# A change to a kernel

A Trainium2 kernel in raw Bass. Each change is traced through the code before it is run; then its result is given, and at the end why.

## The inputs

From the reference program:

~~~python
D_MODEL = 1024
BATCH = 1
SEQ = 1024
DEPTH = 1
DEC_BATCH = 8
DEC_SEQ = 8
PAST_LEN = 2048
PAGE_SIZE = 128
N_HEADS = 8
HEAD_DIM = 64
ATT_WIDTH = N_HEADS * HEAD_DIM
IDX_HEADS = 8
IDX_DIM = 64
TOPK_MAX = 256
Q_BLOCK = 128
HG_HEADS = 4
HG_DK = 128
HG_DV = 128
HG_QK_WIDTH = HG_HEADS * HG_DK
HG_WIDTH = HG_HEADS * HG_DV
HG_CHUNK = 64
PLE_DIM = 256
RMS_EPS = 1e-6
IN_SPLITS = (ATT_WIDTH, ATT_WIDTH, ATT_WIDTH, ATT_WIDTH, IDX_HEADS * IDX_DIM, IDX_DIM, IDX_HEADS, HG_QK_WIDTH, HG_QK_WIDTH, HG_WIDTH, HG_WIDTH, D_MODEL, D_MODEL)
N_IN = sum(IN_SPLITS)
kernel_name = "hybrid_dsa_hgrn2_gated_merge_step"
_drawn_inputs = setup_inputs
def setup_inputs(seed: int = 0) -> dict:
    key = jax.random.key(seed)
    ks = jax.random.split(key, 24)
    n_pages = PAST_LEN // PAGE_SIZE
    n_used = DEC_BATCH * n_pages
    n_phys = n_used + n_used // 4
    def nrm(k, shape, scale):
        return jax.random.normal(k, shape, jnp.float32) * scale
    perm = jax.random.permutation(ks[0], n_phys)
    page_table = perm[:n_used].reshape(DEC_BATCH, n_pages).astype(jnp.int32)
    lb_noise = nrm(ks[1], (DEPTH + 1, HG_QK_WIDTH), 0.3)
    hgrn_lb_logits = lb_noise.at[DEPTH].add(1.0)
    return {
        "x_prompt": nrm(ks[2], (BATCH, SEQ, D_MODEL), 1.0),
        "x_sample": nrm(ks[3], (DEC_BATCH, DEC_SEQ, D_MODEL), 1.0),
        "p_prompt": nrm(ks[4], (DEPTH, BATCH, SEQ, PLE_DIM), 1.0),
        "p_sample": nrm(ks[5], (DEPTH, DEC_BATCH, DEC_SEQ, PLE_DIM), 1.0),
        "cache_k": nrm(ks[6], (DEPTH, n_phys, PAGE_SIZE, N_HEADS, HEAD_DIM), 1.0),
        "cache_v": nrm(ks[7], (DEPTH, n_phys, PAGE_SIZE, N_HEADS, HEAD_DIM), 1.0),
        "cache_kidx": nrm(ks[8], (DEPTH, n_phys, PAGE_SIZE, IDX_DIM), 1.0),
        "state_hgrn": nrm(ks[9], (DEPTH, DEC_BATCH, HG_HEADS, HG_DK, HG_DV), 0.5),
        "page_table": page_table,
        "g_pre": 1.0 + nrm(ks[10], (DEPTH, D_MODEL), 0.05),
        "g_post": 1.0 + nrm(ks[11], (DEPTH, D_MODEL), 0.05),
        "w_in": nrm(ks[12], (DEPTH, D_MODEL, N_IN), D_MODEL ** -0.5),
        "hgrn_lb_logits": hgrn_lb_logits,
        "hgrn_norm_g": 1.0 + nrm(ks[13], (DEPTH, HG_DV), 0.05),
        "w_branch_a": nrm(ks[14], (DEPTH, ATT_WIDTH, D_MODEL), ATT_WIDTH ** -0.5),
        "w_branch_b": nrm(ks[15], (DEPTH, HG_WIDTH, D_MODEL), HG_WIDTH ** -0.5),
        "w_out": nrm(ks[16], (DEPTH, D_MODEL, D_MODEL), D_MODEL ** -0.5),
        "w_ple_gate": nrm(ks[17], (DEPTH, D_MODEL, D_MODEL), D_MODEL ** -0.5),
        "w_ple_proj": nrm(ks[18], (DEPTH, PLE_DIM, D_MODEL), PLE_DIM ** -0.5),
    }
def setup_inputs(seed=0):
    import zlib
    import numpy as np
    out = dict(_drawn_inputs(seed))
    spreads = {}
    factors = {}
    for name, (base, spread) in spreads.items():
        noise = np.random.default_rng([zlib.crc32(name.encode()), seed]).standard_normal(out[name].shape)
        drawn = base * np.exp(spread * noise) if base else spread * noise
        out[name] = jnp.asarray(drawn.astype(out[name].dtype))
    for name, factor in factors.items():
        out[name] = (out[name] * factor).astype(out[name].dtype)
    return out
~~~

## The kernel

This version passes the check below. Parts that the changes do not touch are left out, as marked.

~~~python
import concourse.bass as bass
from concourse import mybir
from contextlib import ExitStack
fp32 = mybir.dt.float32
bf16 = mybir.dt.bfloat16
f32r = mybir.dt.float32r
i32 = mybir.dt.int32
u8 = mybir.dt.uint8
ALU = mybir.AluOpType
ACT = mybir.ActivationFunctionType
AX = mybir.AxisListType
P = 128
D = 1024
KD = D // P
SEQ, BS, TS = 1024, 8, 8
NS = BS * TS
NT = SEQ + NS
QT = SEQ // P
TILES = QT + 1
H, HD = 8, 64
AW = H * HD
HP = AW // P
TOPK = 256
FIRST_SEL = TOPK // P
HH = 4
# ... lines 26 to 32 left out
WC = 256
NW = 2
TC = 384
LEVELS = 7
O_Q, O_K, O_V, O_GA, O_QI, O_KI = 0, 512, 1024, 1536, 2048, 2560
O_WI, O_HQ, O_HF, O_HV, O_HG, O_MA, O_MB = 2624, 2632, 3144, 3656, 4168, 4680, 5704
KIW = O_HQ - O_KI
def rows_of(i):
    return P if i < QT else NS
def hybrid_layer(nc, x_p, x_s, p_p, p_s, ck, cv, cki, st, pt, g_pre, g_post, w_in, lbl, hg_g, w_a, w_b, w_o,
                 w_pg, w_pp, y_p, y_s, k_p, v_p, ki_p, s_p, k_s, v_s, ki_s, s_s):
    with ExitStack() as ctx:
# ... lines 45 to 59 left out
        ident = take(128)
        identb = take(64).bitcast(bf16)
# ... lines 62 to 73 left out
        lb = take(HH)
        omlb = take(HH)
# ... lines 76 to 78 left out
        stat = take(5)
# ... lines 80 to 85 left out
        HN = top[0]
        hnT = take(KD * NT).rearrange("p (k t) -> p k t", k=KD)
        hn_lo = rounded("hn_lo", HN, KD, NT)
        Y = top[0]
        hn_hi = rounded("hn_hi", Y, KD, NT)
# ... lines 91 to 95 left out
        W0 = top[0]
        wbuf = [take(KD * WC).rearrange("p (k n) -> p k n", k=KD) for _ in range(NW)]
        Z = top[0]
        moff = [P * i * (i + 1) // 2 for i in range(QT + 1)]
        def at(start):
            place = [start]
            def here(words):
                a = place[0]
                place[0] += words
                return place_at(a, words)
            return here
# ... lines 107 to 124 left out
        NGB = 3
        xm = at(Z)
        gb = [xm(NT) for _ in range(NGB)]
        zt = [xm(NT) for _ in range(2)]
        ZM = Z + 5 * NT
        mb_p = xm(moff[QT] // 2).bitcast(bf16)
# ... lines 131 to 147 left out
        qT = at(Z)(HP * NT).rearrange("p (k t) -> p k t", k=HP)
        attT = qT
        assert HP * NT <= 5 * NT
        xq = at(ZS)
        KT = xq(HP * NT).rearrange("p (k t) -> p k t", k=HP)
        VN = xq(TILES * AW).rearrange("p (i n) -> p i n", i=TILES)
        KN = VN
        xe = at(YW)
        NPP = 3
# ... lines 157 to 170 left out
        outm = xf(P)
        smx, (snm, srs, sri) = xf(8), [xf(1) for _ in range(3)]
# ... lines 173 to 199 stand in the diff
        xn = at(ZS + HP * NT + TILES * AW)
        gl = [xn(NT), xn(NT), at(Z + HP * NT)(NT)]
        mixT = at(ZS)(KD * NT).rearrange("p (k t) -> p k t", k=KD)
        xo = at(Y + HH * NT)
# ... lines 204 to 219 left out
        slots = []
        def t_slots(name, mat, kc, c0, n, b0=0):
            for c in range(c0, c0 + n, WC):
                units.append((mat, kc, c, WC))
                for half in range(2):
                    slots.append((name, "T", len(units) - 1, half, b0 + (c - c0) // P + half))
        def n_slots(name, mat, c0, n):
            for c in range(c0, c0 + n, WC):
                units.append((mat, KD, c, min(WC, c0 + n - c)))
                for half in range(2):
                    slots.append((name, "N", len(units) - 1, half, c - c0))
        seg = {}
        mark = 0
        def segment(name):
            nonlocal mark
            seg[name] = (mark, len(slots))
            mark = len(slots)
        units.append((w_in, KD, O_KI, KIW))
        slots.append(("ki", "T", 0, 0, 0))
        t_slots("qi", w_in, KD, O_QI, AW)
# ... lines 240 to 245 stand in the diff
        t_slots("q", w_in, KD, O_Q, AW)
        n_slots("k", w_in, O_K, AW)
        segment("qk")
# ... lines 249 to 268 stand in the diff
            return PS[:, 512 * b:512 * (b + 3)]
        T_CHUNKS = [(0, TC), (TC, TC), (2 * TC, NT - 2 * TC)]
        def t_parts(n, dst):
            ps = slot_ps(n)
            two = ps[:, 0:1024].rearrange("p (j t) -> p j t", j=2)[:, :, 0:TC]
            return [(two, dst[:, 0:2 * TC].rearrange("p (j t) -> p j t", j=2)),
                    (ps[:, 1024:1024 + NT - 2 * TC], dst[:, 2 * TC:NT])]
        def qi_pieces(n):
            ps, blk = slot_ps(n), slots[n][4]
# ... lines 278 to 283 left out
        def bank(b, n=1):
            return PS[:, 512 * b:512 * (b + n)]
# ... lines 286 to 289 left out
        NA = len(att_steps)
# ... lines 291 to 308 left out
        def side(view, g, l, right):
            t0, t1 = tokens(g)
            half = 1 << l
            v = view[:, :, t0:t1].rearrange("p h (n b) -> p h n b", b=2 * half)
            return v[:, :, :, half:] if right else v[:, :, :, 0:half]
        def decay(g, l, right):
            t0, t1 = tokens(g)
            half = 1 << l
# ... lines 317 to 334 left out
        def sem(name):
            if name not in made:
                made[name] = ctx.enter_context(nc.semaphore(name))
            return made[name]
        free_sem = {(e, par): sem(f"slot_free_{e}{par}") for e in ("act", "dve") for par in range(2)}
        def freed(n):
            e = "act" if slots[n][0] in FREED_BY_ACT else "dve"
            k = sum((s_[0] in FREED_BY_ACT) == (e == "act") for s_ in slots[n % 2:n + 1:2])
            return free_sem[e, n % 2], k
        def filled(n):
            u = slots[n][2]
            if unit_end[u] == n:
                return sem("unit_used"), u + 1
            return sem("slot_full"), sum(unit_end[s__[2]] != m_ for m_, s__ in enumerate(slots[:n + 1]))
# ... lines 349 to 352 left out
            def run(ins, s_):
                count[s_.name] = count.get(s_.name, 0) + 1
                ins.then_inc(s_, 1)
                eng.wait_ge(s_, count[s_.name])
# ... lines 357 to 359 left out
        def smp_keep(eng, run, copy, e):
            kind, b, x = e
# ... lines 362 to 378 left out
                eng.wait_ge(sem("smp_out"), b + 1)
# ... lines 380 to 397 left out
        def _(sp):
# ... lines 399 to 401 left out
                sp.dma_start(o, i).then_inc(sem("stored"), 16)
# ... lines 403 to 413 left out
            def units_to(n):
                nonlocal nu
                for u in range(nu, min(n, len(units))):
                    mat, kc, c, w = units[u]
                    if u >= NW:
                        sp.wait_ge(*raw_free(u - NW))
                    sp.dma_start(wbuf[u % NW][:, 0:kc, 0:w],
                                 mat[0].rearrange("(k p) n -> p k n", p=P)[:, :, c:c + w])\
                      .then_inc(sem(f"unit_load{u % NW}"), 16)
                nu = max(nu, n)
            for i in range(1, TILES):
# ... lines 425 to 428 left out
                sp.dma_start(xt[i % 3][0:rows_of(i), :], x_rows(i)).then_inc(sem(f"x_load{i % 3}"), 16)
            units_to(3)
            sp.wait_ge(sem("small_load"), 16 * 5)
            for b in range(0, BS, 2):
                idx_load(sp, b)
                if b == 0:
                    units_to(seg_unit["gates"] + 1)
                    sp.wait_ge(sem("ring_free"), 2)
                    store(ki_p[0, 0].rearrange("(i p) d -> p i d", p=P), kiN[:, 0:QT, 0:64])
# ... lines 438 to 465 stand in the diff
                    if n >= NKP:
# ... lines 467 to 473 stand in the diff
            def gates_to(m):
                nonlocal ngl
                for g in range(ngl, min(m, len(back))):
                    if g >= NGL:
                        u = g - NGL + 1
# ... lines 479 to 489 stand in the diff
                if b + 2 < BS:
                    sp.dma_start(S0[b % 2], st[0, b + 2].rearrange("h k v -> k h v"))\
                      .then_inc(sem(f"state_load{b % 2}"), 16)
            sp.wait_ge(sem("hg_state"), QT)
            store(s_p[0, 0].rearrange("h k v -> k h v"), S[QT % 2])
            gates_to(2 * HP)
            sp.wait_ge(sem("gated"), HH)
            sp.wait_ge(sem("stored"), 16 * stores)
# ... lines 498 to 505 left out
            sp.wait_ge(sem("unit_used"), len(units))
# ... lines 507 to 513 left out
            for i in range(TILES):
                sp.wait_ge(sem("out_y"), i + 1)
                r = rows_of(i)
                dst = y_p[0, P * i:P * i + P, :] if i < QT else y_s.rearrange("b t d -> (b t) d")
# ... lines 518 to 523 left out
            sp.wait_ge(sem("stored"), 16 * stores)
        @block.gpsimd
        def _(pool):
# ... lines 527 to 566 left out
                        pool.wait_ge(sem("unit_used"), u - 1)
# ... lines 568 to 591 left out
            for i in range(FIRST_SEL):
                v = mb_p[:, moff[i]:moff[i + 1]]
                run(nc.gpsimd.memset(v, 0.0), s_)
# ... lines 595 to 608 stand in the diff
                run(nc.gpsimd.memset(lm_f, 0.0), s_)
                right = m[:, :, half:blk]
                run(nc.gpsimd.memset(right, 1.0), s_)
                nb = P // blk
# ... lines 613 to 618 left out
            run(nc.gpsimd.memset(stat[0:1, 4:5], 0.0), sem("halvings_done"))
            pool.wait_ge(sem("att_pv"), NA)
            pool.wait_ge(sem("stored"), 16 * 6)
            for n in range(BS * NPG):
# ... lines 623 to 631 stand in the diff
                    run(nc.gpsimd.tensor_tensor(kl, kl, decay(g, l, True), ALU.mult), sem("hg_keys"))
            for k in range(HP):
                pool.wait_ge(sem(f"gate_load{k % NGL}"), 16 * (k // NGL + 1))
                run(nc.gpsimd.tensor_tensor(attT[:, k, :], attT[:, k, :], gl[k % NGL], ALU.mult), sem("att_gated"))
# ... lines 636 to 642 left out
        def _(pe):
            mm = nc.tensor.matmul
            tr = nc.tensor.transpose
            pe.wait_ge(sem("first_consts"), 1)
            def do_slots(name):
                for n in range(*seg[name]):
                    kind, layout, u, half, blk = slots[n]
                    mat, kc, c, w = units[u]
                    if u < SPLIT:
                        pe.wait_ge(sem("w_split"), u + 1)
# ... lines 653 to 659 stand in the diff
                        pe.wait_ge(sem("gated"), HH)
                    ps = slot_ps(n)
                    steps = [(k, wt, xt_) for k in range(kc) for wt, xt_ in terms]
                    if layout == "T":
                        for j, (t0, tn) in enumerate(T_CHUNKS):
                            for m, (k, wt, xt_) in enumerate(steps):
                                last = mm(ps[0:min(w, P), 512 * j:512 * j + tn],
                                          wt[:, k, P * half:min(w, P * half + P)],
                                          xt_[:, k, t0:t0 + tn], start=m == 0, stop=m == len(steps) - 1)
                    else:
                        for j, i in enumerate(range(6 * half, min(6 * half + 6, TILES))):
                            r = rows_of(i)
                            for m, (k, wt, xt_) in enumerate(steps):
                                last = mm(ps[0:r, WC * j:WC * j + w], xt_[:, k, P * i:P * i + r], wt[:, k, 0:w],
                                          start=m == 0, stop=m == len(steps) - 1)
                    if unit_end[u] == n:
                        last.then_inc(sem("unit_used"), 1)
                    else:
                        last.then_inc(sem("slot_full"), 1)
# ... lines 679 to 751 left out
            for n in range(seg["qk"][1] - 2, seg["qk"][1]):
                pe.wait_ge(*freed(n))
            for i in range(TILES):
# ... lines 755 to 758 left out
                for k in range(HP):
                    last = tr(o[:, k, 0:r], KN[0:r, i, P * k:P * k + P], ident[0:r, 0:r])
                last.then_inc(sem("k_turned"), 1)
            do_slots("v")
# ... lines 763 to 786 stand in the diff
                if n >= 1:
                    pe.wait_ge(sem("att_pkept"), n)
                o = bank(4, 2)
                for j in range(i + 1):
                    last = tr(o[:, P * j:P * j + P], Pp[n % NPP][:, P * j:P * j + P], ident)
                last.then_inc(sem("att_pturned"), 1)
            def pv(n):
                i, h = att_steps[n]
                pe.wait_ge(sem("att_pkept"), n + 1)
                if n // 2 >= 2:
                    pe.wait_ge(sem("att_out"), n // 2 - 1)
                p0 = 64 * (h % 2)
                o = bank(6 + (n // 2) % 2)
                for j in range(i + 1):
# ... lines 801 to 813 stand in the diff
            def ring2(kind, b, x):
                r = ring_no[kind, b, x]
# ... lines 816 to 818 left out
            for kind, b, x in smp_plan:
# ... lines 820 to 863 left out
                else:
                    pe.wait_ge(sem("smp_outm"), b + 1)
# ... lines 866 to 876 stand in the diff
                if n >= 3:
                    pe.wait_ge(sem("hg_pairs_kept"), n - 2)
                o = four(bank(n % 3))
# ... lines 880 to 885 stand in the diff
                        pe.wait_ge(sem("hg_q"), q_no[l, g] + 1)
                    if l >= 1:
# ... lines 888 to 894 stand in the diff
                    pe.wait_ge(sem("hg_kd_kept"), n)
                o = four(bank(1))
                for h in range(HH):
                    last = tr(o[0:r, h, :], hk[:, h, t], ident)
# ... lines 899 to 902 left out
                    pe.wait_ge(sem("hg_state"), i - 1)
# ... lines 904 to 907 left out
            def chunk_out(i):
                t = slice(P * i, P * i + P)
                pe.wait_ge(sem("hg_state"), i) if i else pe.wait_ge(sem("hg_state_zero"), 1)
                if i >= 2:
# ... lines 912 to 918 stand in the diff
                pe.wait_ge(sem(f"state_load{b % 2}"), 16 * (b // 2 + 1))
                o = four(bank(0))
# ... lines 921 to 927 left out
                    pe.wait_ge(sem("hg_sstate"), b - 1)
                pe.wait_ge(sem("hg_values"), b + 1)
                u_ = four(bank(2 if b % 2 else 7))
                for h in range(HH):
                    last = mm(u_[:, h, :], KdS[0:NS, h, :], hvm[b % 2][0:NS, P * h:P * h + P], start=True, stop=True)
                last.then_inc(sem("hg_supdate"), 1)
            pe.wait_ge(sem("hg_q"), len(q_no))
# ... lines 935 to 941 stand in the diff
                if i + 1 < QT:
# ... lines 943 to 948 left out
            pe.wait_ge(sem("hg_state"), QT)
            pe.wait_ge(sem("hg_sstate"), BS)
            for h in range(HH):
                pe.wait_ge(sem("hn_squares"), h + 1)
# ... lines 953 to 1005 left out
        def _(act):
# ... lines 1007 to 1025 left out
            def keep(n):
                kind, layout, u, half, blk = slots[n]
                act.wait_ge(*filled(n))
                f = free_sem["act", n % 2]
                ps = slot_ps(n)
                if layout == "T":
                    dst = {"q": qT}[kind]
                    (p0, d0), (p1, d1) = t_parts(n, dst[:, blk, :])
                    run(A(d0, p0, ACT.Copy), ch)
                    run(A(d1, p1, ACT.Copy), f)
                    return
                dst = {"k": KN, "v": VN, "hv": hv}[kind]
                w = units[u][3]
                v = ps.rearrange("p (j n) -> p j n", n=WC)
                if half == 0:
                    run(A(dst[:, 0:6, blk:blk + w], v[:, 0:6, 0:w], ACT.Copy), f)
                else:
                    run(A(dst[:, 6:QT, blk:blk + w], v[:, 0:QT - 6, 0:w], ACT.Copy), ch)
                    run(A(dst[0:NS, QT, blk:blk + w], v[0:NS, QT - 6, 0:w], ACT.Copy), f)
# ... lines 1045 to 1072 left out
            run(A(Wm[0:NS, :], o[0:NS, 0:NS], ACT.Copy), sem("ring_free"))
            for m, (i, c, h) in enumerate(idx_steps):
# ... lines 1075 to 1078 left out
                run(A(rel[m % NREL][:, 0:w], o[:, 0:w], ACT.Relu, scale=HD ** -0.5), sem("ring_free"))
            act.wait_ge(sem("idx_summed"), NI)
            m = 0
            for b in range(BS):
                for c in range(4):
# ... lines 1084 to 1087 left out
                    run(A(kiTc[64:128, 512 * c:512 * c + 512], o[0:64, :], ACT.Copy), sem("ring_free"))
                for c, w in chunks_s:
# ... lines 1090 to 1092 left out
                    run(A(rel[m % NREL][0:NS, 0:w], o[0:NS, 0:w], ACT.Relu, scale=HD ** -0.5), sem("ring_free"))
                    m += 1
# ... lines 1095 to 1116 stand in the diff
                keep(n)
            for i in range(TILES):
                r = rows_of(i)
                act.wait_ge(sem("k_turned"), i + 1)
                o = bank(6 + i % 2).rearrange("p (k t) -> p k t", k=HP)
                run(A(KT[:, :, P * i:P * i + r], o[:, :, 0:r], ACT.Copy), sem("k_kept"))
            act.wait_ge(sem("stored"), 16 * 4)
            for n in range(*seg["v"]):
                keep(n)
            def att_keep(k):
                i, h = att_steps[2 * k]
                act.wait_ge(sem("att_pv"), 2 * k + 2)
                run(A(attT[:, h // 2, P * i:P * i + P], bank(6 + k % 2)[:, 0:P], ACT.Copy), sem("att_out"))
            for n in range(NA + 3):
                if n < NA:
                    i, h = att_steps[n]
                    nk = P * (i + 1)
                    act.wait_ge(sem("att_max"), n + 1)
                    if n == 0:
                        act.wait_ge(sem("unit_used"), SPLIT)
                    if n >= NPP:
                        act.wait_ge(sem("att_pturned"), n - NPP + 1)
                    run(A(Pp[n % NPP][:, 0:nk], bank(2 * (n % 2), 2)[:, 0:nk], ACT.Exp, bias=nm[:, n % 4:n % 4 + 1],
                          scale=HD ** -0.5, accum_out=rsum[:, n % 4:n % 4 + 1]), sem("att_exp"))
                if 2 <= n < NA + 2:
# ... lines 1142 to 1145 left out
                    run(A(PTp[n % 2][:, 0:i + 1, :],
                          bank(4, 2).rearrange("p (j t) -> p j t", t=P)[:, 0:i + 1, :], ACT.Copy), sem("att_pkept"))
# ... lines 1148 to 1151 left out
            for e in smp_plan:
                kind, b, x = e
                if kind == "S" and x == 4:
                    act.wait_ge(sem("smp_max"), b + 1)
                    if b >= 1:
                        act.wait_ge(sem("smp_pturned"), n_pch * b)
                    run(A(Psm, PS[:, 0:SK], ACT.Exp, bias=snm, scale=HD ** -0.5, accum_out=srs), sem("smp_exp"))
# ... lines 1159 to 1190 stand in the diff
                if 2 <= i < QT:
                    act.wait_ge(sem("hg_update"), i - 1)
                dst = KdN[i % 2] if i < QT else KdS
                run(A(dst[0:r, :, :], four(bank(1))[0:r, :, :], ACT.Copy), sem("hg_kd_kept"))
            keep_keys(0, QT)
            keep_keys(1, 0)
            for i in range(QT):
# ... lines 1198 to 1200 left out
                run(A(oT[:, :, P * i:P * i + P], four(bank(3 + i % 2)), ACT.Copy), sem("hg_out_kept"))
            act.wait_ge(sem("hg_sout"), 1)
            run(A(oT[:, :, SEQ:NT], four(bank(0))[:, :, 0:NS], ACT.Copy), sem("hg_last_kept"))
            act.wait_ge(sem("hg_state"), QT)
            act.wait_ge(sem("hg_sstate"), BS)
            def rescale(h):
                act.wait_ge(sem("hn_sum"), h + 1)
                if h >= 2:
                    act.wait_ge(sem("gated"), h - 1)
                (p0, d0), (p1, d1) = t_parts(h, gt[h % 2])
                run(A(d0, p0, ACT.Ln, scale=1.0 / P, bias=epst), ch)
                run(A(d1, p1, ACT.Ln, scale=1.0 / P, bias=epst), sem("hn_mean"))
# ... lines 1213 to 1216 left out
                run(A(sg[h % 2], oT[:, h, :], ACT.Square), sem("hn_squares"))
# ... lines 1218 to 1242 left out
        def _(dve):
# ... lines 1244 to 1270 left out
            run(V.tensor_scalar(omlb, lb, -1.0, 1.0, ALU.mult, ALU.add), sem("omlb_ready"))
# ... lines 1272 to 1285 left out
            for h in range(H):
                p0 = 64 * (h % 2)
# ... lines 1288 to 1294 left out
            for m, (i, c, h) in enumerate(idx_steps):
                w = min(512, P * (i + 1) - c)
                dve.wait_ge(sem("ring_free"), 4 + m + 1)
                dst = isc_p[:, ioff[i] + c:ioff[i] + c + w]
# ... lines 1299 to 1329 left out
            def bias(j):
# ... lines 1331 to 1340 left out
                dst = mb_p[:, moff[i]:moff[i + 1]] if i < QT else mb_s[0:NS, :]
# ... lines 1342 to 1350 left out
            for n in range(NA + 1):
                if n < NA:
                    i, h = att_steps[n]
                    nk, q = P * (i + 1), n % 4
                    dve.wait_ge(sem("att_scores"), n + 1)
                    run(V.tensor_reduce(mx[:, q:q + 1], bank(2 * (n % 2), 2)[:, 0:nk], AX.X, ALU.max), ch)
                    run(V.tensor_scalar(nm[:, q:q + 1], mx[:, q:q + 1], -HD ** -0.5, None, ALU.mult), sem("att_max"))
                if 1 <= n <= NA:
                    i, h = att_steps[n - 1]
                    nk, q = P * (i + 1), (n - 1) % 4
                    dve.wait_ge(sem("att_exp"), n)
                    run(V.reciprocal(rinv[:, q:q + 1], rsum[:, q:q + 1]), ch)
                    p_ = Pp[(n - 1) % NPP][:, 0:nk]
# ... lines 1364 to 1366 left out
            for h in range(H):
                p0 = 64 * (h % 2)
                src = qT[p0:p0 + 64, h // 2, SEQ:NT].rearrange("p (b q) -> p b q", b=BS)
                run(V.tensor_copy(Qz[p0:p0 + 64, h // 2, :, h % 2, :], src), ch if h < H - 1 else sem("queries_spread"))
            for kind, b, x in smp_plan:
                if kind == "S":
# ... lines 1373 to 1375 left out
                    if x == 4:
# ... lines 1377 to 1379 left out
                        run(V.tensor_scalar(snm, snm, -HD ** -0.5, None, ALU.mult), sem("smp_max"))
                elif (kind, b, x) in ring_no and ring_no[kind, b, x] % 2:
                    smp_keep(dve, run, V.tensor_copy, (kind, b, x))
                elif kind == "V":
                    dve.wait_ge(sem("smp_exp"), b + 1)
                    run(V.reciprocal(sri, srs), ch)
                    dve.wait_ge(sem("smp_pv"), b + 1)
                    if b >= 1:
# ... lines 1388 to 1416 stand in the diff
                    run(V.tensor_tensor(hq[:, :, t], hq[:, :, t], dec[:, :, t], ALU.mult), sem("hg_q"))
                else:
                    q = side(hq, g, l - 1, True)
                    run(V.tensor_tensor(q, q, decay(g, l - 1, False), ALU.mult), sem("hg_q"))
            def collect(l, i):
                r = rows_of(i)
# ... lines 1423 to 1429 stand in the diff
                    return
                half = 1 << l
                cols = [v.rearrange("p h (n b) -> p h n b", b=2 * half)[:, :, :, half:]
                        for v in (a_, levelm[0:r, l, :, 0:r], o)]
                run(V.copy_predicated(*cols), sem("hg_pairs_kept"))
            for l in [-1] + list(range(LEVELS)):
# ... lines 1436 to 1442 stand in the diff
                run(V.tensor_scalar(hvm[b % 2][0:NS, :], hv[0:NS, QT, :], b_of[0:NS, b:b + 1], None, ALU.mult),
                    sem("hg_values"))
            values(0)
            values(1)
            for i in range(QT):
# ... lines 1448 to 1451 left out
                for h in range(HH):
                    run(V.scalar_tensor_tensor(out=S[(i + 1) % 2][:, h, :], in0=S[i % 2][:, h, :],
                                               scalar=G[LEVELS][:, h, i:i + 1], in1=u_[:, h, :], op0=ALU.mult,
                                               op1=ALU.add), ch if h < HH - 1 else sem("hg_state"))
# ... lines 1456 to 1460 left out
                for h in range(HH):
                    run(V.scalar_tensor_tensor(out=S1[b % 2][:, h, :], in0=S0[b % 2][:, h, :],
                                               scalar=G[3][:, h, SEQ // TS + b:SEQ // TS + b + 1], in1=u_[:, h, :],
                                               op0=ALU.mult, op1=ALU.add), ch if h < HH - 1 else sem("hg_sstate"))
# ... lines 1465 to 1472 left out
                run(V.tensor_tensor(oT[:, h, :], oT[:, h, :], gl[g % NGL], ALU.mult), sem("gated"))
# ... lines 1474 to 1476 left out
            for g, n in enumerate(range(*seg["merge"]), 2 * HP):
                kind, _l, _u, half, blk = slots[n]
# ... lines 1479 to 1529 left out
~~~

## The check

Each version is built for the chip and then run in the instruction-level simulator with its race detector on. The run must end, and the outputs must be finite and agree with the reference within bounds. A version can fail by a data race, a semaphore race, a deadlock, NaN or inf, wrong values, a read of memory that it has not written, or a refusal by the build. The simulator fills memory that was never written with NaN and refuses most reads of bytes that still belong to an earlier tile.

## Change 1, to the kernel above

~~~diff
--- before.py
+++ after.py
@@ -173,27 +173,29 @@
         C = HH * P
         def four(a):
             return a.rearrange("p (h t) -> p h t", h=HH)
-        hk, hv = KT, VN
-        xg = at(Y)
+        dec, hv = KT, VN
+        xg = at(HN)
         hq = xg(HH * NT).rearrange("p (k t) -> p k t", k=HH)
-        oT = hq
-        dec = xg(HH * NT).rearrange("p (k t) -> p k t", k=HH)
-        xd = at(Y + 2 * HH * NT + 2 * NT)
+        hk = xg(HH * NT).rearrange("p (k t) -> p k t", k=HH)
+        xd = at(Y)
+        oT = xd(HH * NT).rearrange("p (k t) -> p k t", k=HH)
+        S = [four(xd(C)) for _ in range(2)]
+        KdN = [four(xd(C)) for _ in range(2)]
+        KdS = four(xd(C))
+        Am = xd(QT * C + HH * NS)
+        Ap = Am[:, 0:QT * C].rearrange("p (i h t) -> p i h t", i=QT, h=HH)
+        As = Am[:, QT * C:].rearrange("p (h t) -> p h t", h=HH)
         G = [dec]
         for l in range(LEVELS):
             n = (NT if l < 3 else SEQ) >> (l + 1)
             G.append(xd(HH * n).rearrange("p (h n) -> p h n", h=HH))
-        assert Y + 2 * HH * NT + 2 * NT + 2 * HH * NT <= W0 + HH * NT
-        xa_ = at(HN)
-        Am = xa_(TILES * C).rearrange("p (i h t) -> p i h t", i=TILES, h=HH)
-        S = [four(xa_(C)) for _ in range(2)]
-        KdN = [four(xa_(C)) for _ in range(2)]
-        KdS = four(xa_(C))
+        hvT = xd(HH * NT).rearrange("p (k t) -> p k t", k=HH)
         xh = at(ZM)
         S0 = [four(xh(C)) for _ in range(2)]
         hvm = [xh(C) for _ in range(2)]
         S1 = [four(xh(C)) for _ in range(2)]
         xs_ = at(Y + 2 * HH * NT)
+        assert Y + 2 * HH * NT + 4 * NT <= W0
         sg = [xs_(NT) for _ in range(2)]
         gt = [xs_(NT) for _ in range(2)]
         NGL = 3
@@ -240,6 +242,9 @@
         segment("idx")
         t_slots("ga", w_in, KD, O_GA, AW)
         t_slots("hg", w_in, KD, O_HG, AW)
+        t_slots("hq", w_in, KD, O_HQ, AW)
+        t_slots("hf", w_in, KD, O_HF, AW)
+        t_slots("hv", w_in, KD, O_HV, AW)
         t_slots("ma", w_in, KD, O_MA, D)
         t_slots("mb", w_in, KD, O_MB, D)
         segment("gates")
@@ -249,20 +254,25 @@
         n_slots("v", w_in, O_V, AW)
         segment("v")
         SPLIT = len(units)
-        t_slots("hf", w_in, KD, O_HF, AW)
-        t_slots("hq", w_in, KD, O_HQ, AW)
-        n_slots("hv", w_in, O_HV, AW)
-        segment("hgrn")
         for c in range(0, D, WC):
             t_slots("ya", w_a, HP, c, WC, c // P)
             t_slots("yb", w_b, HP, c, WC, c // P)
         segment("merge")
-        FREED_BY_ACT = {"ki", "q", "k", "v", "hf", "hv", "ga", "hg", "ma", "mb"}
-        gate_base = {"ga": 0, "hg": HP, "ma": 2 * HP, "mb": 2 * HP + KD}
-        gates_d = nc.dram_tensor("gates_scratch", (2 * HP + 2 * KD, P, NT), fp32, kind="Internal").ap()
+        FREED_BY_ACT = {"ki", "q", "k", "v", "hq", "hf", "hv", "ga", "hg", "ma", "mb"}
+        slab, n_slabs = {}, 0
+        for kind, n in (("ga", HP), ("hg", HP), ("ma", KD), ("mb", KD), ("hq", HH), ("hk", HH), ("f", HH), ("hv", HH)):
+            slab[kind] = n_slabs
+            n_slabs += n
+        gates_d = nc.dram_tensor("gates_scratch", (n_slabs, P, NT), fp32, kind="Internal").ap()
+        kept_rows = []
+        for n in range(*seg["gates"]):
+            kind = slots[n][0]
+            kept_rows += [(n, "hk"), (n, "f")] if kind == "hf" else [(n, kind)]
+        NK = len(kept_rows)
+        SILU = ("ga", "hg", "hq")
         back = list(range(2 * HP))
         unit_end = {s_[2]: n for n, s_ in enumerate(slots)}
-        back += [gate_base["m" + slots[n][0][1]] + slots[n][4] for n in range(*seg["merge"])]
+        back += [slab["m" + slots[n][0][1]] + slots[n][4] for n in range(*seg["merge"])]
         seg_unit = {name: slots[a][2] for name, (a, b) in seg.items()}
         def slot_ps(n):
             b = 3 * (n % 2)
@@ -438,28 +448,32 @@
                     store(ki_s[0].rearrange("b t d -> (b t) d"), kiN[0:NS, QT, 0:64])
             units_to(seg_unit["gates"] + 1)
             n_silu = 0
-            for g, n in enumerate(range(*seg["gates"])):
-                kind, _l, u, half, blk = slots[n]
+            for g, (n, kind) in enumerate(kept_rows):
+                _k, _l, u, half, blk = slots[n]
                 units_to(u + 2)
-                if kind in ("ga", "hg"):
+                if kind in SILU:
                     n_silu += 1
                     sp.wait_ge(sem("gate_silu"), n_silu)
+                elif kind in ("hk", "f"):
+                    sp.wait_ge(sem("hk_ready" if kind == "hk" else "f_ready"), blk + 1)
                 else:
                     sp.wait_ge(*freed(n))
-                sp.dma_start(gates_d[gate_base[kind] + blk], gb[g % NGB]).then_inc(sem(f"gate_stored{g % NGB}"), 16)
-            units_to(seg_unit["hgrn"])
+                sp.dma_start(gates_d[slab[kind] + blk], gb[g % NGB]).then_inc(sem(f"gate_stored{g % NGB}"), 16)
+            units_to(SPLIT)
             for n in (seg["qk"][1] - 1, seg["qk"][1] - 2):
                 sp.wait_ge(*freed(n))
             store(k_p[0, 0].rearrange("(i p) h d -> p i (h d)", p=P), KN[:, 0:QT, :])
             store(k_s[0].rearrange("b t h d -> (b t) (h d)"), KN[0:NS, QT, :])
-            units_to(seg_unit["hgrn"] + 1)
             for n in (seg["v"][1] - 1, seg["v"][1] - 2):
                 sp.wait_ge(*freed(n))
             store(v_p[0, 0].rearrange("(i p) h d -> p i (h d)", p=P), VN[:, 0:QT, :])
             store(v_s[0].rearrange("b t h d -> (b t) (h d)"), VN[0:NS, QT, :])
-            sp.wait_ge(sem("hn_whole"), 1)
+            sp.wait_ge(sem("unit_used"), SPLIT)
             for b in range(NGB):
-                sp.wait_ge(sem(f"gate_stored{b}"), 16 * len(range(b, 2 * HP + 2 * KD, NGB)))
+                sp.wait_ge(sem(f"gate_stored{b}"), 16 * len(range(b, NK, NGB)))
+            for h in range(HH):
+                sp.dma_start(hk[:, h, :], gates_d[slab["hk"] + h]).then_inc(sem("hg_rows"), 16)
+                sp.dma_start(hq[:, h, :], gates_d[slab["hq"] + h]).then_inc(sem("hg_rows"), 16)
             for kind, b, x in smp_plan:
                 if kind == "K":
                     n = b * NPG + x
@@ -467,7 +481,10 @@
                         sp.wait_ge(sem("kpage_turned"), n - NKP + 1)
                     page_load(sp, kpage[n % NKP], ck, b, x, sem(f"kpage_load{n % NKP}"))
             sp.wait_ge(sem("smp_out"), BS)
-            units_to(seg_unit["hgrn"] + 2)
+            for h in range(HH):
+                sp.dma_start(dec[:, h, :], gates_d[slab["f"] + h]).then_inc(sem("hg_decay_rows"), 16)
+            for h in range(HH):
+                sp.dma_start(hvT[:, h, :], gates_d[slab["hv"] + h]).then_inc(sem("hg_value_rows"), 16)
             for b in range(2):
                 sp.dma_start(S0[b], st[0, b].rearrange("h k v -> k h v")).then_inc(sem(f"state_load{b}"), 16)
             ngl = 0
@@ -479,11 +496,9 @@
                         sp.wait_ge(*((sem("att_gated"), u) if u <= HP else (sem("gate_used"), u - HP)))
                     sp.dma_start(gl[g % NGL], gates_d[back[g]]).then_inc(sem(f"gate_load{g % NGL}"), 16)
                 ngl = max(ngl, m)
+            gates_to(NGL)
+            sp.wait_ge(sem("hv_turned"), TILES)
             units_to(seg_unit["merge"] + NW)
-            for b in range(NGB):
-                sp.wait_ge(sem(f"gate_stored{b}"), 16 * len(range(b, 2 * HP + 2 * KD, NGB)))
-            sp.wait_ge(sem("unit_used"), seg_unit["merge"])
-            gates_to(NGL)
             for b in range(BS):
                 sp.wait_ge(sem("hg_sstate"), b + 1)
                 sp.dma_start(s_s[0, b].rearrange("h k v -> k h v"), S1[b % 2]).then_inc(sem(f"state_stored{b % 2}"), 16)
@@ -595,14 +610,14 @@
                 run(nc.gpsimd.affine_select(out=v, in_=v, compare_op=ALU.is_ge, fill=-BIG, base=P * i,
                                             pattern=[[-1, P * (i + 1)]], channel_multiplier=1),
                     s_ if i < FIRST_SEL - 1 else sem("causal_bias"))
-            for g, n in enumerate(range(*seg["gates"])):
+            n_silu = 0
+            for g, (n, kind) in enumerate(kept_rows):
                 split_to(slots[n][2] + 2)
-                if slots[n][0] in ("ga", "hg"):
+                if kind in SILU:
                     pool.wait_ge(*freed(n))
-                    run(nc.gpsimd.tensor_tensor(gb[g % NGB], gb[g % NGB], zt[g % 2], ALU.mult), sem("gate_silu"))
+                    run(nc.gpsimd.tensor_tensor(gb[g % NGB], gb[g % NGB], zt[n_silu % 2], ALU.mult), sem("gate_silu"))
+                    n_silu += 1
             split_to(SPLIT)
-            pool.wait_ge(sem("unit_used"), SPLIT)
-            run(nc.gpsimd.tensor_tensor(hnT, hn_hi.bitcast(fp32), hn_lo.bitcast(fp32), ALU.add), sem("hn_whole"))
             for l in range(LEVELS):
                 half, blk = 1 << l, 2 << l
                 m = lm_f.rearrange("p (n b) -> p n b", b=blk)
@@ -623,9 +638,10 @@
                 if n >= NVP:
                     pool.wait_ge(sem("vpage_used"), n - NVP + 1)
                 page_load(pool, vpage[n % NVP], cv, n // NPG, n % NPG, sem(f"vpage_load{n % NVP}"))
-            pool.wait_ge(sem("hk_ready"), HH)
+            pool.wait_ge(sem("hg_decay_rows"), 16 * HH)
             for l in range(LEVELS):
-                pool.wait_ge(sem("hg_decay"), l + 1)
+                if l >= 1:
+                    pool.wait_ge(sem("hg_decay"), l)
                 for g in groups_at(l):
                     pool.wait_ge(sem("hg_pairs"), pair_no[l, groups[g][1] - 1] + 1)
                     kl = side(hk, g, l, False)
@@ -653,7 +669,7 @@
                         terms = [(w_hi[u % 2], hn_hi), (w_lo[u % 2], hn_hi), (w_hi[u % 2], hn_lo)]
                     else:
                         pe.wait_ge(sem(f"unit_load{u % NW}"), 16 * (u // NW + 1))
-                        terms = [(wbuf[u % NW], {"ya": attT, "yb": oT}.get(kind, hnT))]
+                        terms = [(wbuf[u % NW], {"ya": attT, "yb": oT}[kind])]
                     if n >= 2:
                         pe.wait_ge(*freed(n - 2))
                     if kind == "yb":
@@ -763,24 +779,28 @@
             for n in range(seg["v"][1] - 2, seg["v"][1]):
                 pe.wait_ge(*freed(n))
             pe.wait_ge(sem("k_kept"), TILES)
-            def scores(n):
+            def scores_of_two(n):
                 i, h = att_steps[n]
+                nk = P * (i + 1)
                 if n >= 2:
-                    pe.wait_ge(sem("att_exp"), n - 1)
+                    pe.wait_ge(sem("att_exp"), n)
                 if h == 0:
                     if i >= FIRST_SEL:
                         pe.wait_ge(sem("topk_bias"), i - FIRST_SEL + 1)
                     else:
                         pe.wait_ge(sem("causal_bias"), 1)
-                p0 = 64 * (h % 2)
-                o = bank(2 * (n % 2), 2)
-                nk = P * (i + 1)
                 for c in range(0, nk, 512):
                     w = min(512, nk - c)
-                    mm(o[:, c:c + w], qT[p0:p0 + 64, h // 2, P * i:P * i + P], KT[p0:p0 + 64, h // 2, c:c + w],
-                       start=True, stop=False)
-                    last = mm(o[:, c:c + w], identb, mb_p[:, moff[i] + c:moff[i] + c + w], start=False, stop=True)
-                last.then_inc(sem("att_scores"), 1)
+                    for e in range(2):
+                        p0 = 64 * e
+                        mm(bank(2 * e, 2)[:, c:c + w], qT[p0:p0 + 64, h // 2, P * i:P * i + P],
+                           KT[p0:p0 + 64, h // 2, c:c + w], start=True, stop=False)
+                for e in range(2):
+                    for c in range(0, nk, 512):
+                        w = min(512, nk - c)
+                        last = mm(bank(2 * e, 2)[:, c:c + w], identb, mb_p[:, moff[i] + c:moff[i] + c + w],
+                                  start=False, stop=True)
+                    last.then_inc(sem("att_scores"), 1)
             def turn_p(n):
                 i, h = att_steps[n]
                 pe.wait_ge(sem("att_normed"), n + 1)
@@ -801,13 +821,16 @@
                     last = mm(o[p0:p0 + 64, 0:P], VN[:, j, HD * h:HD * h + HD], PTp[n % 2][:, j, :],
                               start=j == 0, stop=j == i)
                 last.then_inc(sem("att_pv"), 1)
-            for n in range(NA + 3):
+            for n in range(0, NA + 4, 2):
                 if n < NA:
-                    scores(n)
-                if 2 <= n <= NA + 1:
+                    scores_of_two(n)
+                if 2 <= n < NA + 2:
                     turn_p(n - 2)
-                if n >= 3:
+                if 4 <= n:
                     pv(n - 3)
+                if 2 <= n < NA + 2:
+                    turn_p(n - 1)
+                    pv(n - 2)
             pe.wait_ge(sem("att_out"), NA // 2)
             pe.wait_ge(sem("queries_spread"), 1)
             pe.wait_ge(sem("topk_bias"), NJ)
@@ -866,11 +889,7 @@
                     mm(ring2(kind, b, x)[:, 0:HP * TS], outm, row_of, start=True, stop=True).then_inc(sem("smp_out"), 1)
             for r in range(len(ring_no) - 2, len(ring_no)):
                 pe.wait_ge(*ring_kept(r))
-            pe.wait_ge(sem("hn_whole"), 1)
-            do_slots("hgrn")
-            for n in range(seg["hgrn"][1] - 2, seg["hgrn"][1]):
-                pe.wait_ge(*freed(n))
-            pe.wait_ge(sem("hk_ready"), HH)
+            pe.wait_ge(sem("hg_rows"), 16 * 2 * HH)
             def pairs(l, i):
                 r, t = rows_of(i), slice(P * i, P * i + rows_of(i))
                 n = pair_no[l, i]
@@ -880,6 +899,14 @@
                 for h in range(HH):
                     last = mm(o[0:r, h, 0:r], hk[:, h, t], hq[:, h, t], start=True, stop=True)
                 last.then_inc(sem("hg_pairs"), 1)
+            def turn_values(i):
+                r, t = rows_of(i), slice(P * i, P * i + rows_of(i))
+                if i >= 2:
+                    pe.wait_ge(sem("hv_kept"), i - 1)
+                o = four(bank(3 + i % 2))
+                for h in range(HH):
+                    last = tr(o[0:r, h, :], hvT[:, h, t], ident)
+                last.then_inc(sem("hv_turned"), 1)
             for l in [-1] + list(range(LEVELS)):
                 for g in groups_at(l):
                     if l >= 0:
@@ -888,7 +915,12 @@
                         pe.wait_ge(sem("hg_keys"), k_no[l, g] + 1)
                     for i in range(*groups[g]):
                         pairs(l, i)
+                if l < 0:
+                    pe.wait_ge(sem("hg_value_rows"), 16 * HH)
+                    for i in range(TILES):
+                        turn_values(i)
             pe.wait_ge(sem("hg_pairs_kept"), NPAIR)
+            pe.wait_ge(sem("hv_kept"), TILES)
             def turn_keys(n, i):
                 r, t = rows_of(i), slice(P * i, P * i + rows_of(i))
                 if n >= 1:
@@ -912,7 +944,7 @@
                     pe.wait_ge(sem("hg_out_kept"), i - 1)
                 o = four(bank(3 + i % 2))
                 for h in range(HH):
-                    mm(o[:, h, :], hv[:, i, P * h:P * h + P], Am[:, i, h, :], start=True, stop=False)
+                    mm(o[:, h, :], hv[:, i, P * h:P * h + P], Ap[:, i, h, :], start=True, stop=False)
                     last = mm(o[:, h, :], S[i % 2][:, h, :], hq[:, h, t], start=False, stop=True)
                 last.then_inc(sem("hg_out"), 1)
             def sample_state(b):
@@ -935,7 +967,7 @@
             pe.wait_ge(sem("hg_keys"), len(k_no))
             turn_keys(0, QT)
             for h in range(HH):
-                mm(four(bank(0))[:, h, 0:NS], hv[0:NS, QT, P * h:P * h + P], Am[0:NS, QT, h, 0:NS], start=h == 0,
+                mm(four(bank(0))[:, h, 0:NS], hv[0:NS, QT, P * h:P * h + P], As[0:NS, h, :], start=h == 0,
                    stop=False, skip_group_check=True)
             turn_keys(1, 0)
             for i in range(QT):
@@ -1095,22 +1127,39 @@
             act.wait_ge(sem("idx_weighed"), 5 * BS)
             run(A(isc_s[0:NS, :], PS[0:NS, 0:SK], ACT.Copy), sem("idx_sample_kept"))
             act.wait_ge(sem("stored"), 16 * 2)
-            for g, n in enumerate(range(*seg["gates"])):
+            act.wait_ge(sem("omlb_ready"), 1)
+            n_silu = 0
+            for g, (n, kind) in enumerate(kept_rows):
+                h, f = slots[n][4], free_sem["act", n % 2]
                 act.wait_ge(*filled(n))
                 if g >= NGB:
                     act.wait_ge(sem(f"gate_stored{g % NGB}"), 16 * (g // NGB))
                 (p0, d0), (p1, d1) = t_parts(n, gb[g % NGB])
-                run(A(d0, p0, ACT.Sigmoid), ch)
-                silu = slots[n][0] in ("ga", "hg")
-                run(A(d1, p1, ACT.Sigmoid), ch if silu else free_sem["act", n % 2])
-                if silu:
-                    if g >= 2:
-                        act.wait_ge(sem("gate_silu"), g - 1)
-                    (p0, d0), (p1, d1) = t_parts(n, zt[g % 2])
+                if kind == "hv":
                     run(A(d0, p0, ACT.Copy), ch)
-                    run(A(d1, p1, ACT.Copy), free_sem["act", n % 2])
+                    run(A(d1, p1, ACT.Copy), f)
+                elif kind == "hk":
+                    run(A(d0, p0, ACT.Sigmoid, scale=-1.0), ch)
+                    run(A(d1, p1, ACT.Sigmoid, scale=-1.0), ch)
+                    run(A(gb[g % NGB], gb[g % NGB], ACT.Copy, scale=omlb[:, h:h + 1]), sem("hk_ready"))
+                elif kind == "f":
+                    run(A(d0, p0, ACT.Sigmoid), ch)
+                    run(A(d1, p1, ACT.Sigmoid), f)
+                    run(A(gb[g % NGB], gb[g % NGB], ACT.Identity, scale=omlb[:, h:h + 1], bias=lb[:, h:h + 1]),
+                        sem("f_ready"))
+                else:
+                    silu = kind in SILU
+                    run(A(d0, p0, ACT.Sigmoid), ch)
+                    run(A(d1, p1, ACT.Sigmoid), ch if silu else f)
+                    if silu:
+                        if n_silu >= 2:
+                            act.wait_ge(sem("gate_silu"), n_silu - 1)
+                        (p0, d0), (p1, d1) = t_parts(n, zt[n_silu % 2])
+                        run(A(d0, p0, ACT.Copy), ch)
+                        run(A(d1, p1, ACT.Copy), f)
+                        n_silu += 1
             for b in range(NGB):
-                act.wait_ge(sem(f"gate_stored{b}"), 16 * len(range(b, 2 * HP + 2 * KD, NGB)))
+                act.wait_ge(sem(f"gate_stored{b}"), 16 * len(range(b, NK, NGB)))
             for n in range(*seg["qk"]):
                 if slots[n][0] == "k":
                     act.wait_ge(sem("topk_bias"), NJ)
@@ -1159,32 +1208,10 @@
                 elif e in ring_no and ring_no[e] % 2 == 0:
                     smp_keep(act, run, lambda o, i: A(o, i, ACT.Copy), e)
             act.wait_ge(sem("smp_out"), BS)
-            a0 = seg["hgrn"][0]
-            for n in range(a0, a0 + HH):
-                h = slots[n][4]
-                act.wait_ge(*filled(n))
-                for p_, d_ in t_parts(n, dec[:, h, :]):
-                    run(A(d_, p_, ACT.Sigmoid), ch)
-                (p0, d0), (p1, d1) = t_parts(n, hk[:, h, :])
-                run(A(d0, p0, ACT.Sigmoid, scale=-1.0), ch)
-                run(A(d1, p1, ACT.Sigmoid, scale=-1.0), free_sem["act", n % 2])
-            act.wait_ge(sem("omlb_ready"), 1)
-            for h in range(HH):
-                run(A(hk[:, h, :], hk[:, h, :], ACT.Copy, scale=omlb[:, h:h + 1]), sem("hk_ready"))
-            gated = 0
-            def gate_sig(n):
-                nonlocal gated
-                act.wait_ge(*filled(n))
-                if gated >= 2:
-                    act.wait_ge(sem("sig_used"), gated - 1)
-                (p0, d0), (p1, d1) = t_parts(n, sg[gated % 2])
-                run(A(d0, p0, ACT.Sigmoid), ch)
-                run(A(d1, p1, ACT.Sigmoid), sem("sig_ready"))
-                gated += 1
-            for n in range(a0 + HH, a0 + 2 * HH):
-                gate_sig(n)
-            for n in range(a0 + 2 * HH, seg["hgrn"][1]):
-                keep(n)
+            for i in range(TILES):
+                r = rows_of(i)
+                act.wait_ge(sem("hv_turned"), i + 1)
+                run(A(hv[0:r, i, :], bank(3 + i % 2)[0:r, :], ACT.Copy), sem("hv_kept"))
             def keep_keys(n, i):
                 r = rows_of(i)
                 act.wait_ge(sem("hg_kd_turned"), n + 1)
@@ -1388,29 +1415,12 @@
                         dve.wait_ge(sem("smp_out"), b)
                     run(V.scalar_tensor_tensor(out=outm, in0=bank(7)[:, 0:P], scalar=sri, in1=head_of, op0=ALU.mult,
                                                op1=ALU.mult), sem("smp_outm"))
-            a0 = seg["hgrn"][0]
-            gated = 0
-            def gate(n, dst):
-                nonlocal gated
-                dve.wait_ge(sem("sig_ready"), gated + 1)
-                s_parts = t_parts(n, sg[gated % 2])
-                for j, (p_, d_) in enumerate(t_parts(n, dst)):
-                    run(V.tensor_tensor(d_, p_, s_parts[j][1], ALU.mult), free_sem["dve", n % 2] if j else ch)
-                run(V.memset(stat[0:1, 1:2], 0.0), sem("sig_used"))
-                gated += 1
-            for h in range(HH):
-                dve.wait_ge(*freed(a0 + h))
-                run(V.tensor_scalar(dec[:, h, :], dec[:, h, :], omlb[:, h:h + 1], lb[:, h:h + 1], ALU.mult, ALU.add),
-                    ch if h < HH - 1 else sem("hg_decay"))
-            for n in range(a0 + HH, a0 + 2 * HH):
-                gate(n, hq[:, slots[n][4], :])
-            for l in range(LEVELS):
+            dve.wait_ge(sem("smp_out"), BS)
+            run(V.memset(S[0], 0.0), sem("hg_state_zero"))
+            def decays(l):
                 n = G[l + 1].shape[2]
                 two = G[l][:, :, 0:2 * n].rearrange("p h (n two) -> p h n two", two=2)
                 run(V.tensor_tensor(G[l + 1], two[:, :, :, 0], two[:, :, :, 1], ALU.mult), sem("hg_decay"))
-            for n in range(seg["hgrn"][1] - 2, seg["hgrn"][1]):
-                dve.wait_ge(*freed(n))
-            run(V.memset(S[0], 0.0), sem("hg_state_zero"))
             def scale(l, g):
                 if l == 0:
                     t = slice(*tokens(g))
@@ -1423,7 +1433,7 @@
                 n = pair_no[l, i]
                 dve.wait_ge(sem("hg_pairs"), n + 1)
                 o = four(bank(n % 3))[0:r, :, 0:r]
-                a_ = Am[0:r, i, :, 0:r]
+                a_ = Ap[:, i, :, :] if i < QT else As[0:NS, :, :]
                 if l < 0:
                     run(V.tensor_tensor(a_, o, ident[0:r, 0:r].unsqueeze(1).broadcast_to([r, HH, r]), ALU.mult),
                         sem("hg_pairs_kept"))
@@ -1436,7 +1446,12 @@
                 for g in groups_at(l):
                     for i in range(*groups[g]):
                         collect(l, i)
+                    if l < 0 and g == 0:
+                        dve.wait_ge(sem("hg_decay_rows"), 16 * HH)
                     scale(l + 1, g)
+                if 0 <= l + 1 < LEVELS:
+                    decays(l + 1)
+            dve.wait_ge(sem("hv_kept"), TILES)
             def values(b):
                 if b >= 2:
                     dve.wait_ge(sem("hg_supdate"), b - 1)
~~~

### Trace

1. Hunks in order.
- Layout: `dec` takes KT. `hq` and `hk` move to HN. `oT`, `S`, `KdN`, `KdS`, `Ap`/`As`, `G` and the new `hvT` go at Y.
- Segments: hq, hf and hv join "gates" as T slots, and "hgrn" disappears. `slab`, `kept_rows`, `SILU` are new, and hq is now freed by ACT.
- SP: stores 40 rows and reloads those of hk, hq, f and hv under `hg_rows`, `hg_decay_rows`, `hg_value_rows`. It waits on `hv_turned` before the merge units.
- Pool: `zt` is indexed by `n_silu`, `hn_whole` is gone, and the `hg_decay` count shifts by one.
- PE: scores run in pairs, the attention loop has step 2, and `turn_values` uses banks 3 and 4.
- ACT: new branches for hv, hk and f; hv is evacuated from PSUM.
- DVE: the hgrn gating is gone, `decays(l)` is interleaved, and collect uses `Ap`/`As`.

2. Sizes at Y, in words. `oT` is 0..4352, `S` to 5376, `KdN` to 6400, `KdS` to 6912. `Am` is 8·512+256=4352, to 11264. `G` is 4·(544+272+136+64+32+16+8)=4288, to 15552. `hvT` ends at 19904. `hn_hi` takes 8704. The lines between it and W0 are left out. If they hold two `w_hi` and two `w_lo` of 2048 words, W0 is Y+16896 and Z is Y+20992, so `G` ends below W0 and `hvT` below Z. The printed assert gives only W0≥Y+13056, so this remains a residual risk. `hvT` would cover part of `wbuf`, which matches `sp.wait_ge(sem("hv_turned"), TILES)` before `units_to(seg_unit["merge"] + NW)`.

3. Does anything still use Y or HN when the new data arrive? HN is loaded after `unit_used` reaches SPLIT, so every matmul with `hn_lo` is complete. No later term uses `hnT`, since terms are only `attT` and `oT`. Y receives `S[0]` after `dve.wait_ge(sem("smp_out"), BS)`, and `hvT` after SP's same wait. The last sample matmul completes after all page and probability reads. `dec` over KT is loaded behind the same wait. ACT writes `hv` over VN after `smp_out`.

4. Gate rows. NK=4+4+4+8+4+8+8=40. For g=0..11 the kinds are SILU. ACT at `n_silu`=2 waits `gate_silu`≥1, and that product read `zt[0]`. g=12 is (n,"hk"): it sigmoids with scale -1 into gb[0] after `gate_stored0`≥64, then scales and raises `hk_ready`. g=13 is (n,"f"): it reads the same PSUM slot into gb[1] and raises the free semaphore once. `freed(n)` counts one per slot, so PE's n+2 cannot overwrite before the second read. SP waits `hk_ready` or `f_ready` ≥ blk+1, with blk 0..3. For hv, ma and mb it waits `freed(n)`, which the last write to gb raises. The last row g=39 uses gb[0], and the stored totals are 14, 13 and 13 transfers. Each is awaited by ACT before qT reuses Z and by SP before any reload.

5. Do `lb` and `omlb` exist early? DVE raises `omlb_ready` before the index loop, and ACT now waits for it after that loop. ACT had consumed `idx_summed` by then, so DVE has passed that point and no cycle arises. Scale as a per-partition operand and Identity with a bias are ordinary ACTIVATE operands. Algebra: omlb·sigmoid(-x) is 1-f, and lb+omlb·sigmoid(x) is f.

6. Split and load chain. `units_to(SPLIT)` needs the last k unit split, which needs only q work used, so the k and v stores that follow are not required by it. ACT waits `stored`≥64 before v; of SP's first four stores, the two of ki come earlier and the two of k wait for the qk frees. No cycle.

7. Paired scores. n=0 writes banks 0-1 and 2-3. n=2 waits `att_exp`≥2, so both pairs of banks are read. The opening matmuls of the two heads write different banks, and each bank has one open group closed by the bias matmul, so no `first_mm` clears another group. The Trainium skill's PSUM page warns of two row tiles writing one bank at once; here e=0 and e=1 never share one. `att_scores` rises after each head's last matmul.

8. Loop trips, NA=64. n=2: turn 0, turn 1, pv 0. n=4: turn 2, pv 1, turn 3, pv 2. n=64: turn 62, pv 61, turn 63, pv 62. n=66: pv 63. All 64 occur once. Deadlock? Turn 1 needs `att_normed` 2, whose DVE step 2 first needs `att_scores` 3, already issued. It also needs `att_pkept` 1, from ACT step 2 after exp 2. At n=4, exp 3 needs `att_pturned`≥1. At n=6, pv 4 needs `att_out` 1, which waits for `att_pv` 2, reached at n=4. Turn 5 needs `att_pkept` 5, from ACT step 6, with `att_pturned` 5 and pv 2 behind it. It advances. Where ACT calls `att_keep` is left out; its printed wait 2k+2 is met by pv 2k+1, issued before the pv that needs that bank.

9. HGRN start. PE waits `hg_rows`≥128, the total of eight transfers. DMA completion is unordered, but only the total is used, as the skill's DMA page requires. `dec` needs 64, awaited by DVE before `scale(0,0)` and by Pool before its loop. `hq` and `hk` reach DVE and Pool through `hg_pairs`.

10. Decay counts. After level -1 DVE runs `decays(0)`, giving G[1] and count 1. Pool at l=1 waits 1 and at l=6 waits 6, matching G[l]. `scale(l+1)` uses G[l], made at the end of loop l-2. G[7] is made at the end of loop l=5. PE at level l needs keys of level l-1, whose decay is older still. No circular wait.

11. Values. PE waits `hg_value_rows`≥64, then turns tile i into bank 3+i%2, waiting `hv_kept`≥i-1 for i≥2. Tile 8 has r=64 and ACT reads only [0:64]. Output [r,128] per head fills 512 words, one bank. Pairs use banks 0-2, so DVE never meets ACT. PE waits `hv_kept`≥9 before later use of banks 3 and 4, and DVE before `values`.

12. Masks and initial state. `As[0:NS]` is [64,4,64] and `Ap[:,i]` is [128,4,128]. The ident product writes every element before `copy_predicated`, so nothing is unwritten.

13. Reuse after HGRN. `sg`/`gt` span Y+8704..13056, over `Am` and `G`. ACT writes `sg` after `hg_out` of all chunks, `hg_sout`, `hg_state` and `hg_sstate`, so PE and DVE have finished. `xo` at Y+4352 covers `S[0]`, which SP is storing. SP has `stored` ≥16·stores before its following loads, but the other writers of `xo` are left out. `gl` loads now come right after `smp_out`. The remaining copies after it wait on `smp_out` and their bodies are partly left out.

14. Slot bookkeeping. `freed` and `filled` are recomputed from `slots`. Merge begins at unit SPLIT, with loads counted by u//NW+1, unchanged in form.

15. Weighing. No printed line yields a certain fault. The riskiest new access is the load of `hvT` over the weight area, closed by `smp_out` on entry and `hv_turned` before the merge weights. What could still fail is a hidden size below W0 or an unseen early write in `xo`, a data race. The forecast is that the version passes.

Verdict before the run: it passes the check (chance of passing: 81 in 100).

### Result

The version passed the check. It also gave the right result on a Trainium2 chip.

## Why change 1 passed

A near version failed with a data race:

~~~text
RaceCondition: Single-core race (core 0)
WRITE(buf134_192) without proper synchronization with prior op READ(buf115_173) that updates stored to 112, but this WRITE only waited on stored >= 96. The prior op is SDMA packets on HWDGE queue of SP (qSPDynamicHW) engines 0,1,2,3,4,5,6,7,8,9,10,11,12,13,14,15 (#316 on engine 0).
Prior Instruction I-3259 :  SP DMACopy wait:S[hg_state]>=8 out=[dt.float32@out_5_dram_set:[[128, 128], [16384, 4], [1, 128]]] in=[dt.float32@buf115_173_set:[[512, 128], [128, 4], [1, 128]]] queue=qSPDynamicHW mode=Copy oob_is_err=True cce_op=AluOpType.bypass single_packet=False ant_dge_precooked=True  update:S[stored]+=16
[cut]
~~~

From that version to this one:

~~~diff
--- before.py
+++ after.py
@@ -180,10 +180,10 @@
         xd = at(Y)
         oT = xd(HH * NT).rearrange("p (k t) -> p k t", k=HH)
+        S = [four(xd(C)) for _ in range(2)]
+        KdN = [four(xd(C)) for _ in range(2)]
+        KdS = four(xd(C))
         Am = xd(QT * C + HH * NS)
         Ap = Am[:, 0:QT * C].rearrange("p (i h t) -> p i h t", i=QT, h=HH)
         As = Am[:, QT * C:].rearrange("p (h t) -> p h t", h=HH)
-        S = [four(xd(C)) for _ in range(2)]
-        KdN = [four(xd(C)) for _ in range(2)]
-        KdS = four(xd(C))
         G = [dec]
         for l in range(LEVELS):
~~~

The easiest place to break was where `S[0]` sits against the scratch `sg`. SP stores the final prompt state with `store(s_p[0, 0]..., S[QT % 2])`, that is `S[0]`, after `hg_state` ≥ 8. It is the seventh store (two each for ki, k and v come first), hence `stored` 112. ACT's `run(A(sg[h % 2], oT[:, h, :], ACT.Square), ...)` is ordered behind `hg_state` and `hg_sstate`; no printed wait there covers that store.

Here `S` is taken right after `oT`, so `S[0]` fills words Y+4352 to Y+4864, while `xs_ = at(Y + 2 * HH * NT)` puts `sg[0]` at Y+8704, over `Am` and no outgoing DMA source. The near version took `Am` (4352 words) first, which put `S[0]` exactly at Y+8704. Its message shows I-3259, the `s_p` store, reading `buf115_173` while a later write had waited only for `stored` ≥ 96. The message does not name the writer; ACT's square into `sg[0]` is likely. `xo` covers the new place of `S[0]`; its writers are left out, but SP waits with `sp.wait_ge(sem("stored"), 16 * stores)` after `gated` and before its merge-phase lines that are left out.

The rule comes from code and message: a DMA source may be overwritten by a compute engine only behind that DMA's completion, or must lie elsewhere.

The trace in hindsight. The forecast was right. Step 13 came closest: it placed `sg`/`gt` over `Am` and `G`, and saw that `xo` covers `S[0]`, "which SP is storing". It closed the `sg` write only with "PE and DVE have finished" and did not ask which DMA still reads there; its addresses nevertheless answer that. Step 15 named `hvT` as the riskiest access instead of `S[0]`. Step 2 guessed the sizes below W0; steps 8 and 13 rested partly on left-out lines for `att_keep`, the `xo` writers and the `gl` loads. The pass settles those doubts for the simulator, and the chip run gave the right result.

To carry over. When a layout change moves a buffer that a DMA stores out late, lay its new address against every later scratch region, and for each overlap find the wait on that store's completion, not just on the engines that computed the data.
